# A change to a kernel

A Trainium2 kernel in raw Bass. Each change is traced through the code before it is run; then its result is given, and at the end why.

## The inputs

From the reference program:

~~~python
D_MODEL = 1024
BATCH = 1
SEQ = 256
DEPTH = 2
HEAD_DIM = 64
D_MIX = D_MODEL
GROUP_W = D_MIX // 4
N_HEADS_A = GROUP_W // HEAD_DIM
N_HEADS_B = GROUP_W // HEAD_DIM
N_GROUPS_C = 4
N_GROUPS_D = 4
MOBA_BLOCK = 256
MOBA_TOPK = 3
QBLOCK = 128
ROPE_THETA = 500000.0
ROPE_DIM = HEAD_DIM // 4
SGU_CHUNK = 128
POOL_WINDOWS = (2, 4, 8, 16)
D_FF = 2816
CONV_WIDTH = 3
DN_ALPHA = (2 * DEPTH) ** 0.25
DN_BETA = (8 * DEPTH) ** -0.25
LN_EPS = 1e-5
IN_SIZES = (GROUP_W, GROUP_W, GROUP_W, GROUP_W, GROUP_W, GROUP_W, N_HEADS_B, GROUP_W, GROUP_W, GROUP_W)
IN_SPLITS = tuple(int(s) for s in np.cumsum(IN_SIZES)[:-1])
N_IN = int(sum(IN_SIZES))
CHUNK = 64
DN_HEADS = 8
DN_DK = 128
DN_DV = 128
DN_WIDTH = DN_HEADS * DN_DK
CONV_K = 4
SA_HEADS = 8
SA_HD = 128
SA_WIDTH = SA_HEADS * SA_HD
IDX_HEADS = 8
IDX_HD = 64
TOPK_MAX = 256
Q_BLOCK = 128
XA_HEADS = 4
XA_HD = 256
XA_WIDTH = XA_HEADS * XA_HD
N_MEM = 256
ROPE_DIV = 4
D_FF_2 = ((8 * D_MODEL // 3 + 255) // 256) * 256
def setup_inputs(seed=0):
    out = dict(first_inputs(seed))
    for name, value in second_inputs(seed + 1).items():
        if name != "x":
            out[name + "_2"] = value
    return out
def setup_inputs(seed=0):
    import zlib
    import numpy as np
    out = dict(_drawn_inputs(seed))
    spreads = {}
    factors = {'b_forget': 33.104,
     'sgu_ln_g': 3.576,
     'sgu_ln_b': 5.495,
     'norm_mem_2': 8.0,
     'dn_norm_2': 14.483,
     'norm_final_2': 8.074,
     'norm_ffn_2': 5.857}
    for name, (base, spread) in spreads.items():
        noise = np.random.default_rng([zlib.crc32(name.encode()), seed]).standard_normal(out[name].shape)
        drawn = base * np.exp(spread * noise) if base else spread * noise
        out[name] = __import__('jax').numpy.asarray(drawn.astype(out[name].dtype))
    for name, factor in factors.items():
        out[name] = (out[name] * factor).astype(out[name].dtype)
    return out
~~~

## The kernel

This version passes the check below. Parts that the changes do not touch are left out, as marked.

~~~python
from contextlib import ExitStack
import numpy as np
import concourse.bass as bass
from concourse import mybir
F32 = mybir.dt.float32
F32R = mybir.dt.float32r
I32 = mybir.dt.int32
ALU = mybir.AluOpType
ACT = mybir.ActivationFunctionType
AX_X = mybir.AxisListType.X
P = 128
T = 256
TT = T // P
D = 1024
KD = D // P
# ... lines 16 to 24 left out
CH = 64
NCH = T // CH
# ... lines 27 to 34 left out
def columns(spec):
    at, out = 0, {}
    for name, n in spec:
        out[name] = slice(at, at + n)
        at += n
    return out, at
PC1, NPC1 = columns([("ln1_g", 8), ("ln1_b", 8), ("ln2_g", 8), ("ln2_b", 8), ("conv_w", 3 * 44), ("conv_b", 44),
                     ("pool_scale", 2), ("b_forget", 1), ("sgu_wT", 4 * 128), ("sgu_b", 2 * 128), ("pool_w", 2 * 64)])
# ... lines 43 to 49 stand in the diff
NCC0 = CC["ones"].start
def constants():
    c = np.zeros((P, NCC), np.float32)
    p = np.arange(P)
    t = np.arange(T)
    def put(name, a):
        c[:a.shape[0], CC[name]] = a.reshape(a.shape[0], -1)
    put("ident", np.eye(P))
    put("eps", np.full((P, 1), NORM_EPS))
    put("ln_eps", np.full((P, 1), LN_EPS))
    put("ones", np.ones((P, P)))
    q = p[:, None] + P * np.arange(TT)[None, :]
    put("causal", np.where(t[None, None, :] <= q[:, :, None], 0.0, NEG))
    put("chunk_causal", np.where(t[None, None, :] // CH <= q[:, :, None] // CH, 0.0, NEG))
    s = q[:, :, None, None]
    win = np.array(WINDOWS)[None, None, :, None]
    at = t[None, None, None, :]
    inside = (s <= at) & (s > at - win)
    put("band", inside / np.minimum(at + 1, win) - (s == at))
    half = 8
    inv = (np.float64(THETA) ** (-np.arange(0, 16, 2) / 16)).astype(np.float32)
    ang = t[None, :].astype(np.float32) * inv[p % half][:, None]
# ... lines 72 to 89 stand in the diff
    lev = [((i // (2 * b) == j // (2 * b)) & (i // b > j // b)) for b in (1, 2, 4, 8, 16, 32)]
    put("levels", np.stack(lev, 1).astype(np.float64))
    put("level0T", ((i // 2 == j // 2) & (j > i)).astype(np.float64))
    put("upper", (j >= i).astype(np.float64))
    put("strict", (j > i).astype(np.float64))
    put("eye", (j == i).astype(np.float64))
    sel = np.zeros((8, 8, P))
    sel[np.arange(8), np.arange(8)] = 1.0
    put("select", sel)
# ... lines 99 to 102 left out
    def step(self, ins):
        self.n += 1
        ins.then_inc(self.sem, 1)
        self.eng.wait_ge(self.sem, self.n)
def passes(pe, out, lhs, rhs, start, stop, skip=False):
    pe.matmul(out, lhs[0], rhs[0], start=start, stop=False, skip_group_check=skip)
    pe.matmul(out, lhs[0], rhs[1], start=False, stop=False, skip_group_check=skip)
    return pe.matmul(out, lhs[1], rhs[0], start=False, stop=stop, skip_group_check=skip)
def pair_slot(h):
    return (h % 2) * 2 + h // 2
def features(w, col, n):
    a = w[:, :, col:col + n * P]
    return a.reshape(a.shape[0], KD, P, n, P).transpose(0, 2, 3, 1, 4).reshape(a.shape[0], P, n * HW)
# ... lines 116 to 121 stand in the diff
def lay_first(i):
    w_in, w_o, w_up, w_down = i["w_in"], i["w_o"], i["w_up"], i["w_down"]
    gate = np.zeros((DEPTH, D, P), np.float32)
    gate[:, :, 0:4] = w_in[:, :, 1536:1540]
    av, bv, cu, cv, dp = (w_in[:, :, c:c + 256] for c in (512, 1280, 1540, 1796, 2052))
    cvdp, abv = np.concatenate([cv, dp], axis=2), np.concatenate([av, bv], axis=2)
    parts = {"gate": features(gate, 0, 1), "cu": features(cu, 0, 2)}
    for name, col in (("aq", 0), ("ak", 256), ("bq", 768), ("bk", 1024)):
        parts[name] = features(w_in, col, 2)
    for n in range(2):
        parts[f"cvdp{n}"], parts[f"abv{n}"] = tokens(cvdp, n), tokens(abv, n)
    for n, k in enumerate((4, 6, 0, 2)):
        parts[f"o{n}"] = held(w_o, k)
    for n in range(11):
        parts[f"up{n}"], parts[f"val{n}"] = features(w_up, 256 * n, 2), features(w_up, FF + 256 * n, 2)
        parts[f"down{n}"] = held(w_down, 2 * n)
    w1 = np.ascontiguousarray(np.concatenate([parts[n] for n in LAYOUT_1], axis=2))
    par = np.zeros((DEPTH, P, NPC1), np.float32)
    def cols(name, a):
        par[:, :, PC1[name]] = a.reshape(DEPTH, -1, P).transpose(0, 2, 1)
    for name in ("ln1_g", "ln1_b", "ln2_g", "ln2_b", "conv_b", "pool_scale"):
        cols(name, i[name])
    cols("conv_w", i["conv_w"].reshape(DEPTH, -1))
    par[:, 0:4, PC1["b_forget"]] = i["b_forget"][:, :, None]
    par[:, :, PC1["sgu_wT"]] = i["sgu_w"].transpose(0, 3, 1, 2).reshape(DEPTH, P, -1)
    par[:, :, PC1["sgu_b"]] = np.repeat(i["sgu_b"].reshape(DEPTH, 2, 2, P).transpose(0, 2, 1, 3).reshape(DEPTH, 2, 256), 64, axis=1)
    par[:, :, PC1["pool_w"]] = i["pool_w"].reshape(DEPTH, 2, P, 64).transpose(0, 2, 1, 3).reshape(DEPTH, P, -1)
    rows = np.concatenate([i["sgu_ln_g"], i["sgu_ln_b"]], axis=1)
    ln = np.stack([i[n] for n in ("ln1_g", "ln1_b", "ln2_g", "ln2_b")], axis=1)
    return w1, par, rows, np.ascontiguousarray(ln)
def tiles_of(a):
    return np.ascontiguousarray(a.reshape(T, KD, P).transpose(2, 1, 0))
# ... lines 154 to 158 left out
BOTH_BLOCKS = {f"{name}2": name for name in ("exped", "scored", "shifted", "normed", "turned", "turned_copy", "weighted", "silu",
# ... lines 160 to 174 left out
    def up(self, name, *key, by=1):
        sem = self.handle(name)
        assert (name, *key) not in self.value, (name, key)
        self.count[BOTH_BLOCKS.get(name, name)] += by
        self.value[(name, *key)] = self.count[BOTH_BLOCKS.get(name, name)]
        return sem, by
    def at(self, name, *key):
        sem = self.handle(name)
        return sem, (self.known[(name, *key)] if self.known else 1)
class Area:
    def __init__(self, nc, start, end):
        self.nc, self.at, self.end = nc, start, end
    def take(self, name, shape, dt=F32):
# ... lines 188 to 207 left out
class Stream:
    def __init__(self, sig, raw, hi, lo, units):
        self.sig, self.raw, self.hi, self.lo, self.units = sig, raw, hi, lo, units
# ... lines 211 to 221 left out
        self.parts = [(h, part) for h in range(len(self.halves)) for part in range(2)]
# ... lines 223 to 228 left out
        sig = self.sig
# ... lines 230 to 235 left out
    def high(self, act, h):
        if h >= len(self.halves):
            return
        sig = self.sig
        n, i, u, j = self.halves[h]
        act.wait_ge(*sig.at(f"loaded{n % RAWS}", n))
        if h >= HALVES:
            act.wait_ge(*sig.at("product", h - HALVES))
# ... lines 244 to 248 left out
        sig = self.sig
# ... lines 250 to 269 left out
    def dve(self, dve, pos):
        for q in range(self.at_dve, pos // 2 + 1):
            if q in self.ends and self.ends[q].dve is not None:
                self.ends[q].dve(dve)
            if ("dve", q) in self.hooks:
                self.hooks["dve", q](dve)
        self.at_dve = max(self.at_dve, pos // 2 + 1)
    def pe(self, pe, pos):
        sig = self.sig
        for p in range(self.at_pe, min(pos, len(self.parts))):
# ... lines 280 to 313 left out
            if part == 1:
                mm.then_inc(*sig.up("product", h))
        self.at_pe = max(self.at_pe, pos)
class Mixer1:
    def __init__(self, net, l):
        self.net, self.l = net, l
# ... lines 320 to 323 left out
        sig = net.sig
        def copied(name, dst, bank, unit):
            def act(act):
                act.wait_ge(*sig.at("product", unit().last))
                act.activation(dst, bank[:, :].rearrange("p (i t) -> p i t", i=2), ACT.Copy).then_inc(*sig.up("in_out", l, name))
            return act
        def gate(act):
            act.wait_ge(*sig.at("product", self.u["gate"].last))
            act.activation(self.bf[:, :], b4[0:4, 0:T], ACT.Copy).then_inc(*sig.up("in_out", l, "gate"))
        def gelu_cu(act):
            act.wait_ge(*sig.at("product", self.u["cu"].last))
            act.activation(self.cu[:, :, :], b7[:, :].rearrange("p (i t) -> p i t", i=2), ACT.Gelu
                           ).then_inc(*sig.up("in_out", l, "cu"))
        def cvdp(act):
            act.wait_ge(*sig.at("product", self.u["cvdp"].last))
# ... lines 339 to 342 left out
        def abv(act):
            act.wait_ge(*sig.at("product", self.u["abv"].last))
            for tt, bank in enumerate((b6, b7)):
                act.activation(self.abv[:, tt, :], bank[:, :], ACT.Copy).then_inc(*sig.up("in_out", l, "abv", tt))
        xs = net.xs
# ... lines 348 to 362 left out
        for n, (k, after) in enumerate(((4, "sgu"), (6, "pool"), (0, "A"), (2, "B"))):
# ... lines 364 to 373 left out
    def at(self, half):
        return 2 * (self.u["gate"].first + half)
    def pe(self, pe):
        net, l, sig = self.net, self.l, self.net.sig
# ... lines 378 to 395 left out
        def turn(g):
# ... lines 397 to 403 left out
            mm.then_inc(*sig.up("turned", l, g))
# ... lines 405 to 492 left out
    def act(self, act):
        net, l, sig = self.net, self.l, self.net.sig
# ... lines 495 to 504 left out
        def turned_copy(g):
            name, qt, qk, y0, v0 = self.groups[g]
            n = 4 * (qt + 1)
            act.wait_ge(*sig.at("turned", l, g))
            act.activation(m["pt"][g][:, :, :], net.t1[g][:, 0:n * P].rearrange("p (n q) -> p n q", n=n), ACT.Copy
                           ).then_inc(*sig.up("turned_copy", l, g))
        def high(name, i, dst, src, wait, **more):
            act.wait_ge(*sig.at(*wait))
            act.activation(dst, src, ACT.Copy, **more).then_inc(*sig.up("y_high", l, name, i))
# ... lines 514 to 565 left out
        net, l, sig = self.net, self.l, self.net.sig
# ... lines 567 to 573 left out
    def dve(self, dve):
        net, l, sig = self.net, self.l, self.net.sig
        K, main, m, prm = net.K, net.main, net.mem1, net.prm
        step = net.dve_chain.step
        lf = m["lf"]
        y, ab, lg = lf[:, 0, :], lf[:, 1, :], lf[:, 2, :]
        def weigh(g):
# ... lines 581 to 589 left out
            if g >= 2:
                dve.wait_ge(*sig.at("turned", l, g - 2))
# ... lines 592 to 603 left out
        def rope(j):
# ... lines 605 to 609 left out
            step(dve.tensor_tensor(raw, raw, K("cos").unsqueeze(1).to_broadcast([P, 2, 256]), ALU.mult))
# ... lines 611 to 628 left out
        cv, cen, sq = self.cv[:, :, :].rearrange("p t (g c) -> p (t g) c", g=4), m["cen"], m["sq"]
# ... lines 630 to 681 left out
class Feed1:
    def __init__(self, net, l):
        self.net, self.l = net, l
        sig, chunk, m = net.sig, net.chunk1, net.mem1
# ... lines 686 to 690 left out
        def conv_unit(n, i, val):
# ... lines 692 to 697 left out
            def late(act, n):
# ... lines 699 to 705 left out
                else:
                    act.wait_ge(*sig.at("hid", l, i))
                    if i >= 3:
                        act.wait_ge(*sig.at("product", self.down[i - 3].last))
                    act.activation(net.hs1[0][:, 2 * (i % 3):2 * (i % 3) + 2, :], m["hid"][:, i % 2, :, :], ACT.Copy
                                   ).then_inc(*sig.up("hid_high", l, i))
            def act(act):
                act.wait_ge(*sig.at("product", u.last))
# ... lines 714 to 723 left out
            def dve(dve):
                dve.wait_ge(*sig.at("affine", l, n))
                for tap in (1, 2):
                    for j in range(2):
                        ins = dve.scalar_tensor_tensor(cb[:, j, tap:T], view[:, j, 0:T - tap], taps[:, 2 - tap, c0 + j:c0 + j + 1],
                                                       cb[:, j, tap:T], ALU.mult, ALU.add)
                    if tap == 1:
                        net.dve_chain.step(ins)
                ins.then_inc(*sig.up("tapped", l, n))
                if not val and i:
                    state_low(dve, i - 1)
                if val:
                    dve.wait_ge(*sig.at("silu", l, i))
                    dve.wait_ge(*sig.at("tapped", l, n))
                    if i >= 2:
                        dve.wait_ge(*sig.at("hid_low", l, i - 2))
                    dve.tensor_tensor(hid, g, cb, ALU.mult).then_inc(*sig.up("hid", l, i))
# ... lines 741 to 745 left out
            def dve(dve):
                dve.wait_ge(*sig.at("hid_high", l, i))
                dve.tensor_tensor(net.hs1[1][:, 2 * (i % 3):2 * (i % 3) + 2, :], m["hid"][:, i % 2, :, :],
                                   net.hs1[0][:, 2 * (i % 3):2 * (i % 3) + 2, :].bitcast(F32), ALU.subtract
                                   ).then_inc(*sig.up("hid_low", l, i))
# ... lines 751 to 766 left out
        net, l = self.net, self.l
# ... lines 768 to 778 left out
    def dve(self, dve):
        self.net.main.dve(dve, self.end())
    def pool(self, pool):
        self.net.main.pool(pool, self.end())
class Norm1:
    def __init__(self, net, key, l, y, after, last):
        self.net, self.key, self.l, self.y, self.after, self.last = net, key, l, y, after, last
# ... lines 786 to 790 left out
        net, sig, k_l = self.net, self.net.sig, (self.key, self.l)
# ... lines 792 to 803 left out
        net, sig, k_l = self.net, self.net.sig, (self.key, self.l)
# ... lines 805 to 818 left out
    def dve(self, dve):
        net, sig, k_l = self.net, self.net.sig, (self.key, self.l)
        step = net.dve_chain.step
        net.main.dve(dve, self.end())
        for tt in range(TT):
            for half in range(2):
                c = slice(half * HALF, (half + 1) * HALF)
                if tt == TT - 1 and half == 1:
                    dve.wait_ge(*sig.at("product", self.after().last))
                else:
                    dve.wait_ge(*sig.at("summed", self.more, tt, half))
                if tt == half == 0:
                    dve.wait_ge(*(sig.at("x_tok", *self.before(), 3) if self.key == "ln2" or self.l else sig.at("x_tok_loaded")))
                step(dve.scalar_tensor_tensor(net.xtok[:, tt, c], net.xtok[:, tt, c], ALPHA,
                                              self.y[:, tt * D + half * HALF:tt * D + (half + 1) * HALF], ALU.mult, ALU.add))
                ins = dve.bn_stats(net.bn[:, tt, half, :], net.xtok[:, tt, c])
            step(ins)
            dve.bn_aggr(net.mv[:, tt, :], net.bn[:, tt, :, :]).then_inc(*sig.up("var", *k_l, tt))
        for tt in range(TT):
            dve.wait_ge(*sig.at("var", *k_l, tt))
            dve.wait_ge(*sig.at("root", *k_l, tt))
            step(dve.reciprocal(net.rs[:, tt:tt + 1], net.sd[:, tt:tt + 1]))
            for half in range(2):
                c = slice(half * HALF, (half + 1) * HALF)
                ins = dve.tensor_scalar(net.xn[:, tt, c], net.xtok[:, tt, c], net.mv[:, tt, 0:1], net.rs[:, tt:tt + 1],
                                        ALU.subtract, ALU.mult)
                if not self.last:
                    ins.then_inc(*sig.up("xn", *k_l, tt, half))
                    continue
                if tt == half == 0:
                    dve.wait_ge(*sig.at("ln_rows_" + self.key, self.l))
                step(ins)
                step(dve.tensor_tensor(net.xtok[:, tt, c], net.xn[:, tt, c], net.ln_rows[self.key][:, 0, c], ALU.mult))
                ins = dve.tensor_tensor(net.xtok[:, tt, c], net.xtok[:, tt, c], net.ln_rows[self.key][:, 1, c], ALU.add)
                ins.then_inc(*sig.up("x_final", 2 * tt + half))
        if self.last:
            dve.wait_ge(*sig.at("x_final", 3))
            return
        for i in range(4):
            c = slice(2 * i, 2 * i + 2)
            dve.wait_ge(*sig.at("xt", *k_l, i))
            src = net.x[:, c, :]
            dve.tensor_copy(net.xs[0][:, c, :], src).then_inc(*sig.up("x_high", *k_l, i))
            dve.wait_ge(*sig.at("x_high", *k_l, i))
            dve.tensor_tensor(net.xs[1][:, c, :], src, net.xs[0][:, c, :].bitcast(F32), ALU.subtract
                              ).then_inc(*sig.up("x_low", *k_l, i))
# ... lines 865 to 867 left out
        net, sig, k_l = self.net, self.net.sig, (self.key, self.l)
# ... lines 869 to 882 left out
        net, sig = self.net, self.net.sig
# ... lines 884 to 899 left out
class Norm2:
    def __init__(self, net, key, l, after=None, more=None):
        self.net, self.key, self.l, self.after, self.more = net, key, l, after, more
# ... lines 903 to 907 left out
        net, sig, k_l = self.net, self.net.sig, (self.key, self.l)
# ... lines 909 to 919 left out
        net, sig, k_l = self.net, self.net.sig, (self.key, self.l)
# ... lines 921 to 934 left out
    def dve(self, dve):
        net, sig, k_l = self.net, self.net.sig, (self.key, self.l)
        step = net.dve_chain.step
        if self.after is not None:
            net.main.dve(dve, self.end())
        for tt in range(TT):
            for half in range(2):
                c = slice(half * HALF, (half + 1) * HALF)
                if self.after is not None:
                    if tt == TT - 1 and half == 1:
                        dve.wait_ge(*sig.at("product", self.after().last))
                    else:
                        dve.wait_ge(*sig.at("summed", self.more, tt, half))
                    step(dve.tensor_tensor(net.xtok[:, tt, c], net.xtok[:, tt, c],
                                           net.y[:, tt * D + half * HALF:tt * D + (half + 1) * HALF], ALU.add))
                ins = dve.bn_stats(net.bn[:, tt, half, :], net.xtok[:, tt, c])
            step(ins)
            step(dve.bn_aggr(net.mv[:, tt, :], net.bn[:, tt, :, :]))
            dve.scalar_tensor_tensor(net.ms[:, tt:tt + 1], net.mv[:, tt, 0:1], net.mv[:, tt, 0:1], net.mv[:, tt, 1:2],
                                     ALU.mult, ALU.add).then_inc(*sig.up("var", *k_l, tt))
        for tt in range(TT):
            dve.wait_ge(*sig.at("root", *k_l, tt))
            step(dve.reciprocal(net.rs[:, tt:tt + 1], net.sd[:, tt:tt + 1]))
            for half in range(2):
                c = slice(half * HALF, (half + 1) * HALF)
                ins = dve.tensor_scalar(net.xn2[:, tt, c], net.xtok[:, tt, c], net.rs[:, tt:tt + 1], None, ALU.mult)
                ins.then_inc(*sig.up("xn", *k_l, tt, half))
        for i in range(4):
            dve.wait_ge(*sig.at("x_turned_high", *k_l, i))
            for j in range(2):
                k = 2 * i + j
                ins = dve.scalar_tensor_tensor(net.xs[1][:, k, :], self.tb[i][:, j * T:(j + 1) * T], self.gain[:, k:k + 1],
                                               net.xs[0][:, k, :].bitcast(F32), ALU.mult, ALU.subtract)
            ins.then_inc(*sig.up("x_low", *k_l, i))
# ... lines 969 to 973 left out
class Final:
    def __init__(self, net, after, more):
        self.net, self.after, self.more = net, after, more
# ... lines 977 to 981 left out
        net, sig, main = self.net, self.net.sig, self.net.main
# ... lines 983 to 995 left out
    def dve(self, dve):
        net, sig = self.net, self.net.sig
        step = net.dve_chain.step
        net.main.dve(dve, self.end())
        for tt in range(TT):
            for half in range(2):
                c = slice(half * HALF, (half + 1) * HALF)
                if tt == TT - 1 and half == 1:
                    dve.wait_ge(*sig.at("product", self.after().last))
                else:
                    dve.wait_ge(*sig.at("summed", self.more, tt, half))
                dve.tensor_tensor(net.xtok[:, tt, c], net.xtok[:, tt, c], net.y[:, tt * D + half * HALF:tt * D + (half + 1) * HALF],
                                  ALU.add).then_inc(*sig.up("x_new", tt, half))
            dve.wait_ge(*sig.at("x_squared", tt, 1))
            dve.tensor_tensor(net.ms[:, tt:tt + 1], net.bn[:, tt, 0, 0:1], net.bn[:, tt, 1, 0:1], ALU.add
                              ).then_inc(*sig.up("square", tt))
            dve.wait_ge(*sig.at("root", "final", tt))
            step(dve.reciprocal(net.rs[:, tt:tt + 1], net.sd[:, tt:tt + 1]))
            if tt == 0:
                dve.wait_ge(*sig.at("gain_loaded"))
            for half in range(2):
                c = slice(half * HALF, (half + 1) * HALF)
                dve.wait_ge(*sig.at("x_new", tt, half))
                dve.scalar_tensor_tensor(net.xn2[:, tt, c], net.xtok[:, tt, c], net.rs[:, tt:tt + 1], net.mem2["gain"][:, c],
                                         ALU.mult, ALU.mult).then_inc(*sig.up("finished", tt, half))
    def pool(self, pool):
        self.net.main.pool(pool, self.end())
    def sp(self, sp):
        net, sig = self.net, self.net.sig
        net.main.send(sp, len(net.main.sources))
        sp.wait_ge(*sig.at("turned_x", "norm_ffn", DEPTH - 1, 3))
        sp.dma_start(net.mem2["gain"][:, :], net.a["norm_final"].to_broadcast([P, D])).then_inc(*sig.up("gain_loaded", by=16))
# ... lines 1028 to 1033 left out
class Feed2:
    def __init__(self, net, l):
        self.net, self.l = net, l
        sig, chunk, m = net.sig, net.chunk2, net.mem2
        ready = net.norm_ready("norm_ffn", l)
        self.units, self.down = [], []
        def high(act, i):
            act.wait_ge(*sig.at("hid", "second", l, i))
            if i >= 3:
                act.wait_ge(*sig.at("product", self.down[i - 3].last))
# ... lines 1044 to 1050 left out
        def gate_unit(i):
            bank = net.bank[(2 * i) % 4]
            def act(act):
                act.wait_ge(*sig.at("product", u.last))
# ... lines 1055 to 1060 left out
            def dve(dve):
                if i:
                    low(dve, i - 1)
# ... lines 1064 to 1066 left out
        def value_unit(i):
# ... lines 1068 to 1071 left out
            def dve(dve):
                dve.wait_ge(*sig.at("product", u.last))
                dve.wait_ge(*sig.at("silu", "second", l, i))
                if i >= 2:
                    dve.wait_ge(*sig.at("hid_low", "second", l, i - 2))
                dve.tensor_tensor(m["hid"][:, i % 2, :, :], m["gates"][:, i % 2, :, :],
                                  bank[:, :].rearrange("p (i t) -> p i t", i=2), ALU.mult).then_inc(*sig.up("hid", "second", l, i))
                if i == 10:
                    low(dve, i)
# ... lines 1081 to 1090 left out
        net, l = self.net, self.l
# ... lines 1092 to 1101 left out
    def dve(self, dve):
        self.net.main.dve(dve, self.end())
    def pool(self, pool):
        self.net.main.pool(pool, self.end())
class Mixer2:
    def __init__(self, net, l):
        self.net, self.l = net, l
        sig, chunk, m = net.sig, net.chunk2, net.mem2
        xs, bank = net.xs, net.bank
# ... lines 1111 to 1114 left out
        def add(name, layout, x, banks_used, release, act=None, dve=None, parts=None, **more):
            need = [released[b] for b in banks_used if b in released]
            out = bank[banks_used[0]] if layout == "features" else [bank[b][:, :] for b in banks_used]
            u[name] = Unit([(chunk(l, n), 2) for n in (parts or [name])], layout, x, out, need, act=act, dve=dve, **more)
            for b in banks_used:
                released[b] = release
            self.order.append(name)
        def two(b):
            return bank[b][:, :].rearrange("p (i t) -> p i t", i=2)
        def rows(act):
            act.wait_ge(*sig.at("product", u["sm"].last))
# ... lines 1126 to 1129 left out
        def silu(act, c):
            name, hf, dst = self.conv[c]
            act.wait_ge(*sig.at("tapped2", l, c))
            act.activation(dst, m["cb"][:, c % 2, :, :], ACT.Silu).then_inc(*sig.up("silu2", l, c))
            if name[0] in "qk":
# ... lines 1135 to 1138 left out
                act.activation(m["keys"][:, j, :, :], dst, ACT.Square).then_inc(*sig.up("squared", l, hf, j))
        def conv_unit(name, hf, b, before):
            c, n = len(self.conv), int(name[1])
            dst = m["set"][hf]["qkv".index(name[0])][:, 2 * (n % 2):2 * (n % 2) + 2, :]
            self.conv.append((name, hf, dst))
            c0 = 8 * "qkv".index(name[0]) + 2 * n
            cb = m["cb"][:, c % 2, :, :]
            def act(act):
                act.wait_ge(*sig.at("product", u[name].last))
                if c >= 2:
                    act.wait_ge(*sig.at("silu2", l, c - 2))
                for j in range(2):
                    ins = act.activation(cb[:, j, :], two(b)[:, j, :], ACT.Copy, scale=taps[:, 3, c0 + j:c0 + j + 1])
# ... lines 1152 to 1154 left out
            def dve(dve):
                dve.wait_ge(*sig.at("affine2", l, c))
                for tap in (1, 2, 3):
                    for j in range(2):
                        ins = dve.scalar_tensor_tensor(cb[:, j, tap:T], two(b)[:, j, 0:T - tap], taps[:, 3 - tap, c0 + j:c0 + j + 1],
                                                       cb[:, j, tap:T], ALU.mult, ALU.add)
                    if tap < 3:
                        net.dve_chain.step(ins)
                ins.then_inc(*sig.up("tapped2", l, c))
            add(name, "features", xs, [b], ("tapped2", l, c), act=act, dve=dve)
            return c
        def z_unit(name, hf, b, before):
            n = int(name[1])
            dst = m["set"][hf][3][:, 2 * (n % 2):2 * (n % 2) + 2, :]
            def act(act):
                act.wait_ge(*sig.at("product", u[name].last))
                act.activation(dst, two(b), ACT.Silu).then_inc(*sig.up("in_out2", l, name))
                if before is not None:
                    silu(act, before)
            add(name, "features", xs, [b], ("in_out2", l, name), act=act)
        b, before = 5, None
# ... lines 1176 to 1183 left out
        def plain(name, dst, b, x=xs, rope=None):
            def act(act):
                act.wait_ge(*sig.at("product", u[name].last))
                act.activation(dst, two(b), ACT.Copy).then_inc(*sig.up("in_out2", l, name))
            add(name, "features", x, [b], ("in_out2", l, name), act=act)
            if rope is not None:
                self.rope_hooks(name, dst, *rope)
        def token_unit(name, dst, bs, x):
            def act(act):
                act.wait_ge(*sig.at("product", u[name].last))
                for tt in range(TT):
                    ins = act.activation(dst[:, tt, :], bank[bs[tt]][:, :], ACT.Copy)
# ... lines 1196 to 1205 stand in the diff
            j += 1
        for c in range(2):
            token_unit(f"sv{c}", m["sv"][:, :, c * HALF:(c + 1) * HALF], [4 + 2 * c, 5 + 2 * c], xs)
        u["sv1"].need = u["sv1"].need + [("rot_read", l, 9), ("rot_read", l, 10)]
        def gate_unit(k, n, b):
            name = f"gl{k}{n}"
            def act(act):
                act.wait_ge(*sig.at("product", u[name].last))
# ... lines 1214 to 1216 left out
                elif n == 0:
                    act.wait_ge(*sig.at("half_bias", l))
                for i in range(2):
                    at = 8 * k + 2 * n + i
                    ins = act.activation(m["gate"][:, n % 2, i, :], two(b)[:, i, :], ACT.Tanh, scale=0.5,
# ... lines 1222 to 1225 left out
            add(name, "features", xs, [b], ("gated", l, k, n), act=act)
# ... lines 1227 to 1235 left out
        def branch_unit(k, n, b):
# ... lines 1237 to 1240 left out
            def dve(dve):
                acc, gate = m["acc"][:, 2 * n:2 * n + 2, :], m["gate"][:, n % 2, :, :]
                dve.wait_ge(*sig.at("product", u[name].last))
                dve.wait_ge(*sig.at("gated", l, k, n))
                if k == 0:
                    dve.scalar_tensor_tensor(acc, gate, 1.0, two(b), ALU.add, ALU.mult).then_inc(*sig.up("merged", l, k, n))
                else:
                    net.dve_chain.step(dve.scalar_tensor_tensor(gate, gate, 1.0, two(b), ALU.add, ALU.mult))
                    dve.tensor_tensor(acc, acc, gate, ALU.add).then_inc(*sig.up("merged", l, k, n))
                if k == 2 and n:
                    merged_low(dve, n - 1)
                if k == 2 and n == 3:
                    merged_low(dve, 3)
            add(name, "features", m["o"][k], [b], ("merged", l, k, n), act=act, dve=dve)
# ... lines 1255 to 1258 left out
        for i in range(4):
            plain(f"xq{i}", m["xq"][:, 2 * i:2 * i + 2, :], 4 + i % 2)
        for i in range(4):
            plain(f"mk{i}", m["mk"][:, 2 * i:2 * i + 2, :], 4 + i % 2, x=m["mn"])
# ... lines 1263 to 1277 left out
        for n in range(4):
            self.order.append(f"out{n}")
            u[f"out{n}"] = Unit([(chunk(l, f"out{n}"), 2)], (2 * n, n == 3), [v[:, 2 * n:2 * n + 2, :] for v in m["ms"]],
                                [net.y[:, tt * D:(tt + 1) * D] for tt in range(TT)], [("merged_low", l, n)], more=("out", l))
# ... lines 1282 to 1284 left out
    def sp(self, sp):
        net, l, sig, m = self.net, self.l, self.net.sig, self.net.mem2
        if l == 0:
            sp.wait_ge(*sig.at("x_final", 3))
            sp.dma_start(m["turns"][:, 0, :].bitcast(I32), net.a["positions"].to_broadcast([P, T])
# ... lines 1290 to 1298 left out
        at, out = start, {}
        for name, gap in gaps:
            at += gap
            out[name] = at
        return out
    def at(self, half):
        return 2 * (self.u["sm"].first + half)
    def step_at(self, hf, name):
        return self.at(0) + self.steps[hf][name]
    def rope_hooks(self, name, dst, j, perm, cos, sin):
        net, l, sig, m = self.net, self.l, self.net.sig, self.net.mem2
# ... lines 1310 to 1317 stand in the diff
            self.turn_pair(dve, dst, j, rot[:, :].rearrange("p (i t) -> p i t", i=2), cos, sin)
        self.u[name].hooks = {("pe", 2): pe, ("dve", 3): dve}
    def turn_pair(self, dve, raw, j, rot, cos, sin):
        net, l, sig, m = self.net, self.l, self.net.sig, self.net.mem2
        w = raw.shape[1]
        r = m["rope"][:, 0:w, :]
        dve.wait_ge(*sig.at("rotated2", l, j))
        if j:
            dve.wait_ge(*sig.at("roped2", l, j - 1))
        dve.tensor_tensor(r, rot, sin.unsqueeze(1).to_broadcast([P, w, T]), ALU.mult).then_inc(*sig.up("rot_read", l, j))
        net.dve_chain.step(dve.tensor_tensor(raw, raw, cos.unsqueeze(1).to_broadcast([P, w, T]), ALU.mult))
        dve.wait_ge(*sig.at("rot_read", l, j))
        dve.tensor_tensor(raw, raw, r, ALU.add).then_inc(*sig.up("roped2", l, j))
    def pe(self, pe):
        net, l, sig = self.net, self.l, self.net.sig
# ... lines 1333 to 1339 left out
        pe.matmul(bank[2][:, 0:T], K("perm64"), m["ik"][:, :], start=True, stop=True).then_inc(*sig.up("rotated2", l, 0))
# ... lines 1341 to 1352 left out
        pe.wait_ge(*sig.at("rot_read", l, 0))
# ... lines 1354 to 1405 left out
        net, l, sig = self.net, self.l, self.net.sig
# ... lines 1407 to 1468 left out
        net, l, sig = self.net, self.l, self.net.sig
# ... lines 1470 to 1512 left out
        net, l, sig = self.net, self.l, self.net.sig
# ... lines 1514 to 1554 left out
    def index_pe(self, pe, qt, half):
        net, l, sig, m = self.net, self.l, self.net.sig, self.net.mem2
        nk = (qt + 1) * P
        net.main.pe(pe, self.at(half))
        if qt == 0:
            pe.wait_ge(*sig.at("roped2", l, 10))
# ... lines 1561 to 1568 left out
    def scores_pe(self, pe, g):
        net, l, sig, m = self.net, self.l, self.net.sig, self.net.mem2
# ... lines 1571 to 1573 left out
        if g == 0:
            pe.wait_ge(*sig.at("roped2", l, 8))
# ... lines 1576 to 1580 left out
        net, l, sig, m = self.net, self.l, self.net.sig, self.net.mem2
# ... lines 1582 to 1589 left out
        net, l, sig, m = self.net, self.l, self.net.sig, self.net.mem2
# ... lines 1591 to 1600 left out
        net, l, sig, m = self.net, self.l, self.net.sig, self.net.mem2
# ... lines 1602 to 1609 left out
        net, l, sig, m = self.net, self.l, self.net.sig, self.net.mem2
# ... lines 1611 to 1617 left out
        net, l, sig, m = self.net, self.l, self.net.sig, self.net.mem2
# ... lines 1619 to 1629 left out
        net, l, sig = self.net, self.l, self.net.sig
# ... lines 1631 to 1711 left out
        net, l, sig = self.net, self.l, self.net.sig
# ... lines 1713 to 1755 left out
        net, l, sig, m = self.net, self.l, self.net.sig, self.net.mem2
# ... lines 1757 to 1760 left out
        for half in range(2):
# ... lines 1762 to 1765 left out
        net, l, sig, m = self.net, self.l, self.net.sig, self.net.mem2
# ... lines 1767 to 1774 left out
        net, l, sig, m = self.net, self.l, self.net.sig, self.net.mem2
# ... lines 1776 to 1781 left out
        net, m = self.net, self.net.mem2
# ... lines 1783 to 1789 left out
        l, sig = self.l, self.net.sig
# ... lines 1791 to 1794 left out
        l, sig = self.l, self.net.sig
# ... lines 1796 to 1800 left out
    def dve(self, dve):
        net, l, sig = self.net, self.l, self.net.sig
        K, main, m, bank = net.K, net.main, net.mem2, net.bank
        step, prm = net.dve_chain.step, net.prm2
# ... lines 1805 to 1836 left out
        def unit_key(hf, j):
            dst = m["set"][hf][j // 2][:, 2 * (j % 2):2 * (j % 2) + 2, :]
# ... lines 1839 to 1900 left out
        net, sig, m = self.net, self.net.sig, self.net.mem2
        K, step = net.K, net.dve_chain.step
# ... lines 1903 to 1910 left out
            ins = dve.tensor_scalar(a[:, j, :], pos, K("freq")[:, j:j + 1], None, ALU.mult)
# ... lines 1912 to 1921 left out
        net, l, sig = self.net, self.l, self.net.sig
        K, main, m, bank = net.K, net.main, net.mem2, net.bank
        step, h, tokq = net.dve_chain.step, m["half"], m["tokq"]
# ... lines 1925 to 1965 left out
            dve.tensor_tensor(h["at"][:, pr, :], squares(tt), h["e"][:, pr, :], ALU.mult).then_inc(*sig.up("at_made", l, hf, tt))
# ... lines 1967 to 1982 left out
        net, l, sig = self.net, self.l, self.net.sig
        K, main, m, bank = net.K, net.main, net.mem2, net.bank
        step, h = net.dve_chain.step, m["half"]
# ... lines 1986 to 2010 left out
    def scan_dve(self, dve, hf, unit_key):
        net, l, sig = self.net, self.l, self.net.sig
        K, main, m, bank = net.K, net.main, net.mem2, net.bank
        step, h = net.dve_chain.step, m["half"]
# ... lines 2015 to 2037 left out
        for tt in range(TT):
            pr = slice(4 * tt, 4 * tt + 4)
            dve.wait_ge(*sig.at("o_squared", l, hf, tt))
            dve.tensor_reduce(m["o_ms"][:, pr], h["sq"][:, pr, :], AX_X, ALU.add).then_inc(*sig.up("o_mean", l, hf, tt))
# ... lines 2042 to 2044 left out
            dve.tensor_tensor(h["sq"][:, pr, :], h["o"][:, pr, :], m["o_ms"][:, pr].unsqueeze(2).to_broadcast([P, 4, P]), ALU.mult
                              ).then_inc(*sig.up("o_normed", l, hf, tt))
# ... lines 2047 to 2058 left out
        net, l, sig, m = self.net, self.l, self.net.sig, self.net.mem2
        step, nk = net.dve_chain.step, (qt + 1) * P
# ... lines 2061 to 2071 left out
        net, l, sig, m = self.net, self.l, self.net.sig, self.net.mem2
        step, nk = net.dve_chain.step, (qt + 1) * P
# ... lines 2074 to 2083 left out
        net, l, sig, m = self.net, self.l, self.net.sig, self.net.mem2
        step = net.dve_chain.step
# ... lines 2086 to 2096 left out
        net, l, sig, m = self.net, self.l, self.net.sig, self.net.mem2
# ... lines 2098 to 2102 left out
class Net:
    def __init__(self, nc, ctx, a, out, known):
        self.nc, self.a, self.out = nc, a, out
        self.sig = sig = Signals(nc, ctx, known)
        area = Area(nc, (nc.sbuf_base + 31) // 32 * 32, SBUF_END)
        self.const = area.take("const_sb", [P, NCC2])
        self.xs = [area.take(f"x_{n}", [P, KD, T], F32R)[:, :, :] for n in ("hi", "lo")]
# ... lines 2110 to 2119 left out
        self.dve_chain, self.pool_chain = (Chain(None, sig.handle(n)) for n in ("dve_step", "pool_step"))
# ... lines 2121 to 2142 left out
    def first_memory(self, area):
# ... lines 2144 to 2155 left out
        for name, shape in (("aqk", [P, 4, T]), ("bqk", [P, 4, T]), ("abv", [P, 2, 512]), ("cv", [P, 2, 256]),
# ... lines 2157 to 2160 left out
            m[name] = mixer.take(name, shape)
# ... lines 2162 to 2170 left out
        m["rope"] = over.take("rope", [P, 2, 2, T])
        m["sgu"] = m["cu"]
        m["sq"], m["pooled"] = (mixer.take(n, s) for n, s in (("sq", [P, 8, 64]), ("pooled", [P, 2, 256])))
        m["mixed"] = m["sq"][:, :, :].rearrange("p (i t a) c -> p i t (a c)", i=2, t=2)
# ... lines 2175 to 2186 left out
    def second_memory(self, area):
# ... lines 2188 to 2191 left out
        def place(name, at, shape, dt=F32):
            return Area(nc, start + 1024 * at, SBUF_END).take(name, shape, dt)
        def pair(name, at):
            return [place(f"{name}_{n}", at + 8 * i, [P, KD, T], F32R)[:, :, :] for i, n in enumerate(("hi", "lo"))]
        m["set"] = [[place(f"{n}_set{hf}", 16 * hf + 4 * i, [P, 4, T])[:, :, :] for i, n in enumerate("qkvz")] for hf in range(2)]
        m["pos"], m["turns"] = place("pos", 16, [P, T]), place("turns", 17, [P, 2, T])
        m["angle"], m["half_sine"] = place("angle", 19, [P, 2, T]), place("half_sine", 21, [P, 2, T])
        m["half"] = h = {}
        for i, (n, other) in enumerate((("kb", "w"), ("kd", None), ("vb", "u"), ("at", None), ("mt", "sq"), ("ti", None), ("e", "t"),
                                        ("es", "y"))):
            h[n] = place(n, 32 + 4 * i, [P, NP, CH if n in SQUARES else P])[:, :, :]
            if other in SQUARES:
                h[other] = h[n]
            elif other:
                h[other] = place(other, 32 + 4 * i, [P, NP, P])[:, :, :]
        h["o"] = h["u"]
        h["ot"] = place("o_turned", 52, [P, TT, 4, P])[:, :, :, :]
        h["st"], h["vn"] = place("state", 56, [P, 2, 4, P])[:, :, :, :], place("v_new", 60, [P, 4, P])[:, :, :]
        h["qd"], h["ge"] = (place(n, 64 + 4 * i, [P, 4, T])[:, :, :] for i, n in enumerate(("q_decayed", "ge_spread")))
        m["rowq"], m["ge_row"] = place("rowq", 72, [8, QTY, T]), place("ge_row", 77, [8, T])
        m["cb"], m["keys"] = place("conv2", 78, [P, 2, 2, T]), place("keys", 82, [P, 4, 2, T])
        m["o"] = [pair("o_dn", 90), pair("o_sa", 48), pair("o_xa", 16)]
        m["small"] = place("small", 90, [8, 3, T])
# ... lines 2215 to 2220 stand in the diff
        m["r"] = [place(f"index{qt}", 16, [P, 8, (qt + 1) * P])[:, :, :] for qt in range(TT)]
        m["sc"], m["wk"], m["mask"] = place("sc", 24, [P, T]), place("wk", 25, [P, T]), place("mask", 26, [P, TT, T])
        m["sm"] = ([place(f"sm2_{g}", 32 + 2 * g, [P, 4, P])[:, :, :] for g in range(2)]
                   + [place(f"sm2_{g}", 40 + 4 * (g % 2), [P, 4, T])[:, :, :] for g in range(2, 6)])
        m["pt"] = ([place(f"pt2_{g}", 36 + 2 * g, [P, 4, P])[:, :, :] for g in range(2)]
                   + [place(f"pt2_{g}", 32 + 4 * (g % 2), [P, 8, P])[:, :, :] for g in range(2, 6)])
        m["acc"], m["gate"] = place("merged", 64, [P, KD, T])[:, :, :], place("gate2", 72, [P, 2, 2, T])
        m["xq"], m["mk"], m["mem"] = (place(n, at, [P, KD, T])[:, :, :] for n, at in (("xq", 0), ("mk", 8), ("mem", 8)))
        m["mem"] = place("mem_tok", 8, [P, TT, D])[:, :, :]
        m["mv"], m["mn"] = place("mv2", 78, [P, TT, D])[:, :, :], pair("mem", 16)
        m["ms"] = pair("merged", 0)
        m["gates"], m["hid"] = place("gates2", 48, [P, 2, 2, T]), place("hid2", 52, [P, 2, 2, T])
        self.hs2 = [place(f"hid2_{n}", 56 + 6 * i, [P, 6, T], F32R)[:, :, :] for i, n in enumerate(("hi", "lo"))]
        self.xn2 = place("xn2", 32, [P, TT, D])
        m["gain"] = place("final_gain", 16, [P, D])
# ... lines 2236 to 2255 left out
    def ln_dram(self, l, key):
        i = 0 if key == "ln1" else 2
        return self.a["ln_rows"][l:l + 1, i:i + 2, :].to_broadcast([P, 2, D])
# ... lines 2259 to 2269 left out
    def run(self):
        nc, sig, a, main, const = self.nc, self.sig, self.a, self.main, self.const
        xT = self.xn[:, :, :].rearrange("p t (k c) -> p (t k) c", c=T)
        with nc.Block() as block:
            @block.sync
            def _(sp):
# ... lines 2276 to 2281 left out
                sp.dma_start(self.mem1["rows"][:, :, :], a["rows1"].rearrange("(o l) n -> o l n", o=1).to_broadcast([P, DEPTH, 512])
# ... lines 2283 to 2299 left out
            def _(act):
                act.wait_ge(*sig.at("x_loaded"))
                for i in range(4):
                    c = slice(2 * i, 2 * i + 2)
                    act.activation(self.xs[0][:, c, :], xT[:, c, :], ACT.Copy).then_inc(*sig.up("x_high", "start", 0, i))
# ... lines 2305 to 2308 left out
            def _(dve):
                self.dve_chain.eng = dve
                dve.memset(self.mem1["on"][:, :], 1.0).then_inc(*sig.up("ones_set"))
                for i in range(4):
                    c = slice(2 * i, 2 * i + 2)
                    dve.wait_ge(*sig.at("x_high", "start", 0, i))
                    dve.tensor_tensor(self.xs[1][:, c, :], xT[:, c, :], self.xs[0][:, c, :].bitcast(F32), ALU.subtract
# ... lines 2316 to 2330 left out
def lay_second(i):
    w = i["w_in_2"]
    at = dict(zip("dq dk dv dz db da sq sk sv iq ik iw xq gl".split(),
                  np.cumsum([0, D, D, D, D, 8, 8, D, D, D, 512, 64, 8, D]).tolist()))
    small = np.zeros((DEPTH, D, 256), np.float32)
    for n, name in enumerate(("db", "da", "iw")):
        small[:, :, 32 * n:32 * n + 8] = w[:, :, at[name]:at[name] + 8]
    for n in range(2):
        small[:, :, P + 64 * n:P + 64 * (n + 1)] = w[:, :, at["ik"]:at["ik"] + 64]
    parts = {"sm": features(small, 0, 2)}
# ... lines 2341 to 2349 stand in the diff
    for j in range(4):
        parts[f"mk{j}"] = features(kv, 256 * j, 2)
    for c in range(2):
        for n in range(2):
            parts[f"sv{c}{n}"] = tokens(w[:, :, at["sv"] + HALF * c:at["sv"] + HALF * (c + 1)], n)
            parts[f"mv{c}{n}"] = tokens(kv[:, :, D + HALF * c:D + HALF * (c + 1)], n)
    for k in range(3):
        for n in range(4):
            parts[f"gl{k}{n}"] = features(w, at["gl"] + D * k + 256 * n, 2)
            parts[f"wb{k}{n}"] = features(i["w_branch_2"][:, k], 256 * n, 2)
    for n in range(4):
        parts[f"out{n}"] = held(i["w_out_2"], 2 * n)
    for n in range(11):
        parts[f"fin{n}"], parts[f"fval{n}"] = features(i["w_ffn_in_2"], 256 * n, 2), features(i["w_ffn_in_2"], FF + 256 * n, 2)
        parts[f"fout{n}"] = held(i["w_ffn_out_2"], 2 * n)
    par = np.zeros((DEPTH, P, NPC2), np.float32)
    for name in ("norm_mix", "norm_mem", "norm_ffn", "b_gate", "conv_w", "dn_norm"):
        par[:, :, PC2[name]] = i[name + "_2"].reshape(DEPTH, -1, P).transpose(0, 2, 1)
    for name in ("a_log", "dt_bias"):
        par[:, 0:8, PC2[name]] = i[name + "_2"][:, :, None]
    return np.ascontiguousarray(np.concatenate([parts[n] for n in LAYOUT_2], axis=2)), par
def kernel(**inputs):
# ... lines 2372 to 2376 left out
    arrays = {"xT": tiles_of(i["x"][0]), "x": i["x"][0], "w1": w1, "par1": par1, "rows1": rows1, "ln_rows": ln_rows, "w2": w2, "par2": par2,
              "mem": i["mem_2"][0], "positions": i["positions_2"],
              "norm_final": i["norm_final_2"].reshape(1, D), "const": constants()}
    known = {}
    for _ in range(2):
        nc = bacc.Bacc("TRN2", target_bir_lowering=False, num_devices=1)
        dram = {n: nc.dram_tensor(n, v.shape, mybir.dt.from_np(v.dtype), kind="ExternalInput").ap() for n, v in arrays.items()}
        out = nc.dram_tensor("out", (T, D), F32, kind="ExternalOutput").ap()
        known = build(nc, dram, out, known)
    r = run(nc, [arrays], core_ids=[0])
    return r.results[0]["out"].reshape(1, T, D)
~~~

## The check

Each version is built for the chip and then run in the instruction-level simulator with its race detector on. The run must end, and the outputs must be finite and agree with the reference within bounds. A version can fail by a data race, a semaphore race, a deadlock, NaN or inf, wrong values, a read of memory that it has not written, or a refusal by the build. The simulator fills memory that was never written with NaN and refuses most reads of bytes that still belong to an earlier tile.

## Change 1, to the kernel above

~~~diff
--- before.py
+++ after.py
@@ -43,7 +43,7 @@
 PC2, NPC2 = columns([("norm_mix", 8), ("norm_mem", 8), ("norm_ffn", 8), ("b_gate", 24), ("conv_w", 4 * 24),
                      ("dn_norm", 1), ("a_log", 1), ("dt_bias", 1)])
 CC, NCC = columns([("ident", 128), ("perm64", 128), ("select", 8 * 128), ("ln_eps", 1), ("ones", 128), ("eps", 1),
-                   ("chunk_causal", 2 * 256), ("perm128", 128), ("freq", 2), ("levels", 6 * CH), ("upper", CH),
+                   ("chunk_causal", 2 * 256), ("freq", 2), ("levels", 6 * CH), ("upper", CH),
                    ("strict", CH), ("level0T", CH), ("eye", CH),
                    ("causal", 2 * 256), ("band", 2 * 4 * 256), ("cos", 256), ("sin", 256)])
 NCC2 = CC["causal"].start
@@ -72,18 +72,17 @@
     roped = ((p % 64) < 16)[:, None]
     put("cos", np.where(roped, np.cos(ang), 1.0))
     put("sin", np.where(roped, np.sin(ang), 0.0))
-    for name, dim, h in (("perm64", 64, 8), ("perm128", 128, 16)):
-        m = np.zeros((P, P))
-        for d in range(P):
-            if d % dim < h:
-                m[d + h, d] = -1.0
-            elif d % dim < 2 * h:
-                m[d - h, d] = 1.0
-        put(name, m)
+    m = np.zeros((P, P))
+    for d in range(P):
+        if d % 64 < half:
+            m[d + half, d] = -1.0
+        elif d % 64 < 2 * half:
+            m[d - half, d] = 1.0
+    put("perm64", m)
     f = np.zeros((P, 2))
     inv128 = (np.float64(THETA) ** (-np.arange(16) * 2.0 / 32)).astype(np.float32)
     inv64 = (np.float64(THETA) ** (-np.arange(8) * 2.0 / 16)).astype(np.float32)
-    f[:32, 0] = inv128[p[:32] % 16]
+    f[0:16, 0], f[32:48, 0] = inv128, -inv128
     f[:, 1] = np.where(p % 64 < 16, inv64[p % 8], 0.0)
     put("freq", f)
     i, j = p[:, None] % CH, np.arange(CH)[None, :]
@@ -116,6 +115,9 @@
 def tokens(w, half):
     a = w[:, half * HALF:(half + 1) * HALF, :]
     return a.reshape(a.shape[0], 4, P, HALF).transpose(0, 2, 1, 3).reshape(a.shape[0], P, 2 * HW)
+def across(w):
+    a = w.reshape(w.shape[0], D, 8, P)
+    return np.concatenate([a[..., 0:16], a[..., 32:48], a[..., 16:32], a[..., 48:P]], axis=3).reshape(w.shape[0], D, D)
 def held(w, k):
     a = w[:, k * P:(k + 2) * P, :]
     return a.reshape(a.shape[0], 2, P, D).transpose(0, 2, 1, 3).reshape(a.shape[0], P, 2 * HW)
@@ -1196,10 +1198,23 @@
                 ins.then_inc(*sig.up("in_out2", l, name))
             add(name, "tokens", x, bs, ("in_out2", l, name), act=act, parts=[name + "0", name + "1"])
         cs, sn = net.tables[:, 0:2, :], net.tables[:, 2:4, :]
+        def across_unit(name, dst, b, j):
+            cos, sin = (v[:, 0, :].unsqueeze(1).to_broadcast([P, 2, T]) for v in (cs, sn))
+            def dve(dve):
+                r = m["rope_across"]
+                dve.wait_ge(*sig.at("product", u[name].last))
+                if j == 1:
+                    net.dve_chain.step(dve.memset(r[CH:P, :, :], 0.0))
+                dve.tensor_tensor(r[0:32, :, :], two(b)[32:64, :, :], sin[32:64, :, :], ALU.mult)
+                dve.tensor_tensor(r[32:64, :, :], two(b)[0:32, :, :], sin[0:32, :, :], ALU.mult)
+                net.dve_chain.step(dve.tensor_tensor(two(b), two(b), cos, ALU.mult))
+                dve.tensor_tensor(dst, two(b), r, ALU.add).then_inc(*sig.up("roped2", l, j))
+                dve.wait_ge(*sig.at("roped2", l, j))
+            add(name, "features", xs, [b], ("roped2", l, j), dve=dve)
         j = 1
         for t in ("sq", "sk"):
             for i in range(4):
-                plain(f"{t}{i}", m[t][:, 2 * i:2 * i + 2, :], 5 - i % 2, rope=(j, "perm128", cs[:, 0, :], sn[:, 0, :]))
+                across_unit(f"{t}{i}", m[t][:, 2 * i:2 * i + 2, :], (5, 6, 7, 4)[i], j)
                 j += 1
         for i in range(2):
             plain(f"iq{i}", m["iq"][:, 2 * i:2 * i + 2, :], 5 - i % 2, rope=(j, "perm64", cs[:, 1, :], sn[:, 1, :]))
@@ -1310,8 +1325,7 @@
         rot = net.bank[6 + j % 2]
         def pe(pe):
             pe.wait_ge(*sig.at("in_out2", l, name))
-            if j >= 3:
-                pe.wait_ge(*sig.at("rot_read", l, j - 2))
+            pe.wait_ge(*sig.at("roped2", l, 8))
             pe.matmul(rot[:, :], net.K(perm), dst.rearrange("p i t -> p (i t)"), start=True, stop=True
                       ).then_inc(*sig.up("rotated2", l, j))
         def dve(dve):
@@ -2215,6 +2229,7 @@
         for i, n in enumerate(("y2", "ab2", "lf2", "on2", "beta")):
             m[n] = place(n, 93 + i, [8, T])
         m["ea"] = place("ea", 98, [8, 1])
+        m["rope_across"] = place("rope_across", 46, [P, 2, T])[:, :, :]
         m["ik"], m["rope"] = place("ik", 106, [P, T])[:, :], place("rope2", 107, [P, 2, T])
         m["sq"], m["sk"] = (place(n, 8 * i, [P, KD, T])[:, :, :] for i, n in enumerate(("sq2", "sk2")))
         m["iq"], m["sv"] = place("iq", 78, [P, 4, T])[:, :, :], place("sv", 82, [P, TT, D])[:, :, :]
@@ -2341,9 +2356,12 @@
     for n, name in zip("qkvz", ("dq", "dk", "dv", "dz")):
         for j in range(4):
             parts[f"{n}{j}"] = features(w, at[name] + 256 * j, 2)
-    for n in ("sq", "sk", "xq"):
+    for n in ("sq", "sk"):
+        turned = across(w[:, :, at[n]:at[n] + D])
         for j in range(4):
-            parts[f"{n}{j}"] = features(w, at[n] + 256 * j, 2)
+            parts[f"{n}{j}"] = features(turned, 256 * j, 2)
+    for j in range(4):
+        parts[f"xq{j}"] = features(w, at["xq"] + 256 * j, 2)
     for j in range(2):
         parts[f"iq{j}"] = features(w, at["iq"] + 256 * j, 2)
     kv = i["w_mem_kv_2"]
~~~

### Trace

1. Hunks in order.
   - `CC` loses `("perm128", 128)`, so `NCC2` falls by 128.
   - `constants()` builds only `perm64`; column 0 of `freq` becomes `inv128` on rows 0:16 and `-inv128` on rows 32:48.
   - `across(w)` is a new host reorder of each 128-wide head.
   - `across_unit` replaces `plain(... rope=(j, "perm128", ...))` for sq0..3 and sk0..3. It uses banks 5, 6, 7, 4 and `m["rope_across"]`, increments `roped2`, and drops `in_out2`, `rotated2` and `rot_read` for j = 1..8.
   - The PE hook in `rope_hooks` now waits on `roped2` 8.
   - `rope_across` is placed at 46, `[P, 2, T]`, 2 KiB.
   - `lay_second` permutes the sq and sk weights and lays out xq separately.

2. Constants. `half` is 8 here, so `d % 64 < half` and `d % 64 < 2 * half` reproduce the old perm64 (dim 64, h 8). `perm128` stood after `ones`, so `NCC0` does not move. Later columns move down together by name. The printed direct use at `rotated2` 0 names `perm64`, and the hook now receives only `"perm64"`. No printed user of `perm128` remains.

3. Does the permutation match the frequencies? `across` concatenates old 0:16, 32:48, 16:32, 48:128, and the widths 16+16+16+80 make 128. New rows 0..15 hold old 0..15, new 16..31 hold old 32..47, and new 32..47 hold old 16..31. The rope pair (d, d+16) becomes (p, p+32).

4. Row by row.
   - Row 0 gets `two(b)[32]` times `sin[32]`. The frequency at 32 is -inv128[0], so the term is -x[16] sin, as the old -1 entry at `m[d + h, d]` gave.
   - Row 32 gets x[0] times `sin[0]`, which is positive, as before.
   - Row 16 uses `sin[48]` and row 48 uses `sin[16]`. Both frequencies are 0, so the sine is 0 and the cosine is 1.
   - Rows 64..127 come from the memset of `r[CH:P, :, :]`, with cos 1.
   - The cosine at 32..47 is even in the angle.

   The permutation applies to both sq and sk, so the q·k sums keep the same terms. sv, iq and xq are not permuted. The values agree.

5. Do negative angles survive the table code? `a[:, j, :] = pos * freq` is printed, but the reduction through `turns` is left out. A reduction by rounding or by truncation is odd about zero, while a floor-like fix might not be. The printed lines do not decide this, and nothing printed shows a failure.

6. Legality of the four DVE forms. The first product has input 0 in PSUM at partition 32, input 1 in SBUF at 32, and output in SBUF at 0, over 32 rows. The second has inputs at 0 and output at 32. Only one tensor input is in PSUM each time, which meets the PSUM rule in the Trainium skill. No instruction has two SBUF inputs in different quadrants, because each has one SBUF tensor input. The in-place `two(b)` write is fp32, a 4-byte dtype. Shapes are [32, 2, 256] on both sides, and [128, 2, 256] for the other two.

7. DVE ordering inside a unit, j = 1. The memset is stepped. Two products write r and read the bank, then `two(b) *= cos` is stepped. The Trainium skill calls the VectorE queue strict FIFO, but says a same-engine read after write still needs a semaphore. The final add reads r and `two(b)` after the wait on the cosine product, which was issued last of the three. The cosine product overwrites the bank after both reads have been issued ahead of it in the FIFO. The unit then waits on its own `roped2`, so for j = 2 the writes of r follow the previous add's read. Rows 64:128 are not touched again before j = 8. Layer 1 memsets again at its own j = 1.

8. Is the bank evacuated before reuse?
   - sq0..3 take banks 5, 6, 7, 4; sk0..3 take the same. `add` gives sk0 need `("roped2", l, 1)`, sk1 j = 2, sk2 j = 3, sk3 j = 4.
   - iq0 on bank 5 needs `roped2` 5; iq1 on bank 4 needs `roped2` 8.
   - Rot banks: j = 9 gives 6+1 = 7, last used by sk2 (j = 7). j = 10 gives 6, last used by sk1 (j = 6). The wait on `roped2` 8 covers both.
   - sv1 on 6, 7 gets `roped2` 6 and 7 from `released`, plus the printed `rot_read` 9 and 10.
   - sv0 on 4, 5 gets iq's `in_out2`.

9. First use of banks 6 and 7 by sq1 and sq2. If an earlier unit used them, `released` supplies the wait. The conv and z bank rotation is left out, as are the banks of the half steps. The old hook wrote rot into bank 7 at j = 1 and bank 6 at j = 2 with only an `in_out2` wait. That alone does not prove the banks free, and the printed lines show no half-step use of 6 or 7.

10. Semaphore counts. `roped2` is incremented only on DVE: j = 0 and 9, 10 in `turn_pair`, 1..8 in the unit. Counts follow emission order on one queue. `turn_pair` for j = 9 waits on `roped2` 8, which exists. Scores wait on 8 and the index on 10, both still produced. The old `rot_read` j - 2 wait would have named values no longer made for j = 9 and 10 (7 and 8). It is gone.

11. Could the release through DVE deadlock? PE at sk0 waits for DVE's end of sq0, four units back. That end waits only for sq0's product. PE at iq0's hook waits for sk3's end, whose product was issued earlier. For a cycle, DVE would need to sit before sq0's end on a half step that PE issues after sk0. The conv units already tie PE to DVE through `tapped2` in the same stream. The step placement is partly left out, and no cycle appears.

12. Memory at 46..48. `at` is index 3, placed at 44, and it receives `squares(tt)` times e. If `at` is in `SQUARES` with NP = 8 it takes 8·64·4 = 2048 bytes and ends at 46. `mt` begins at 48. `sm2_3` and `sm2_5` cover 44..48, and scores wait on `roped2` 8 before those groups exist, so the rope reads are over. In layer 1 the memset waits for sq0's product, far behind layer 0's softmax. `xn2` ends at 40 and `gates2` starts at 48.

13. `dst` is now written by DVE instead of ACT, over set 0 (0..16). z set 0 sits at 12..16, under sk2 and sk3. Would an ACT or Pool reader of set 0 still be open? The late readers of that set are in lines left out. The DVE's own reads precede in its queue, and PE's reads precede the product that is waited for. No printed ACT read of the final z use appears; this remains the least certain handover.

14. Weighing. The arithmetic closes by row, banks by `released` and the `roped2` 8 wait, and r by the steps and the closing wait. The riskiest new access is the r buffer at 46 beside live half-1 data, closed by the 2 KiB width of `at` if it is a square. Hidden readers of set 0 and the table reduction leave some doubt. The forecast is a pass.

Verdict before the run: it passes the check (chance of passing: 77 in 100).

### Result

The version failed with a data race.

~~~text
RaceCondition: Single-core race (core 0)
WRITE(bank5) without proper synchronization with prior op READ(bank5) which is DVE instruction #644, but this WRITE is only synchronized with DVE instructions through #643.
Prior Instruction I-21344 : DVE TensorTensor wait:S[dve_step]>=182 out=[dt.float32@rope_across_150_set:[[512, 32], [1, 512]]] in=[dt.float32@bank5_set+16384:[[512, 32], [1, 512]], dt.float32@tables_104_set+33280:[[1024, 32], [0, 2], [1, 256]]] op=AluOpType.mult 
Current Instruction I-21346 : DVE TensorTensor out=[dt.float32@bank5_set:[[512, 128], [1, 512]]] in=[dt.float32@bank5_set:[[512, 128], [1, 512]], dt.float32@tables_104_set:[[1024, 128], [0, 2], [1, 256]]] op=AluOpType.mult  update:S[dve_step]++1
~~~

## Trying a fix

The current I-21346 is the cosine product of `across_unit`, writing all 128 partitions of `bank5` in place. The prior I-21344, DVE instruction #644, is the first product: its input `bank5` starts at 16384, partition 32 at 512 elements each, and it writes `rope_across`. Only #643 and earlier are known finished. The change issues both products without a step, then lets `two(b)` overwrite what they read; step 7 took issue order as enough, which it is not for this write after a read. Partitions 0 to 31, read by the second product, are equally exposed, on every bank from 4 to 7. A repair must wait for both reads before the overwrite. Stepping the second product does so with one wait, as `conv_unit` steps the last of its pair. `turn_pair` is ordered by separate waits.

~~~diff
--- before.py
+++ after.py
@@ -1207,5 +1207,5 @@
                     net.dve_chain.step(dve.memset(r[CH:P, :, :], 0.0))
                 dve.tensor_tensor(r[0:32, :, :], two(b)[32:64, :, :], sin[32:64, :, :], ALU.mult)
-                dve.tensor_tensor(r[32:64, :, :], two(b)[0:32, :, :], sin[0:32, :, :], ALU.mult)
+                net.dve_chain.step(dve.tensor_tensor(r[32:64, :, :], two(b)[0:32, :, :], sin[0:32, :, :], ALU.mult))
                 net.dve_chain.step(dve.tensor_tensor(two(b), two(b), cos, ALU.mult))
                 dve.tensor_tensor(dst, two(b), r, ALU.add).then_inc(*sig.up("roped2", l, j))
~~~

The wait on the second product also covers the first, issued before it on the same engine, so both bank reads are finished before the cosine product writes. The stepped cosine product still guards the final add. The added `dve_step` increments are counted by the chain itself, no memory is taken, and the wait depends only on DVE, so no deadlock arises. What remains is a fault hidden so far: set 0 handed to DVE writes, or the 46 to 48 range. Chance of passing: 80 in 100.

The patched version passed the check.

The run confirms that one wait on the second product covers both reads, and it showed no further fault in set 0 or at 46 to 48; the patched version was not run on a chip. The patch cures the fault and keeps the whole change. The printed code shows no other place that needs mending.

## Why change 1 failed

The deciding rule comes from the message: a VectorE write over bytes that an earlier VectorE instruction reads needs synchronization with that read, such as a wait on the completion of that read or of a later compute instruction on that engine. Before the change the printed path of the sq and sk units had no DVE write to a bank: ACT copied the product out, and `turn_pair` only read the rotated copy.

On a chip the case is unclear. The skill states that the DRAIN does not make a same-engine read-after-write safe, and measures only that; it gives no measurement for a write after a read at the same addresses. By the skill's model of held instructions the second product starts only after the first has finished, since its inputs start in another quadrant. The cosine product's inputs start in the second product's quadrant and its output goes to PSUM, so the printed lines show no hold on it. None of this is run on a chip.

The trace in hindsight. Step 7 went wrong. It says "The cosine product overwrites the bank after both reads have been issued ahead of it in the FIFO" and closes the write-after-read on issue order alone, having quoted the skill's need for a semaphore only for reads after writes. The printed code shows the kernel's own habit: `turn_pair` puts `dve.wait_ge(*sig.at("roped2", l, j - 1))` before rewriting its buffer, and value units wait on `hid_low` before rewriting `hid`, though DVE made that read itself. Listing the increments between the two products and the in-place write gives none.

The same step's claim that the add is covered by the cosine product's wait holds, since that later instruction's completion was awaited.

Step 13 repeats the habit: "The DVE's own reads precede in its queue" is order of issue, not a wait; the patched version passed with that handover as it stood. Step 6 calls the four forms legal, and the build did not refuse them. Step 14 carries the error of step 7 on: it closes the banks by `released` and the `roped2` 8 wait, which order one unit after another and not the in-place write inside a unit, and it names the r buffer as the riskiest access.

To carry over. When a change adds a VectorE write, in place or not, count the completion waits or explicit drains between it and every earlier VectorE read of those bytes; for this check, queue order alone does not order a VectorE write after a VectorE read.
